# A change to a kernel

A Trainium2 kernel in raw Bass. Each change is traced through the code before it is run; then its result is given, and at the end why.

## The inputs

From the reference program:

~~~python
D_MODEL = 1024
BATCH = 1
SEQ = 256
DEPTH = 1
DEC_BATCH = 1
DEC_SEQ = 2048
PAST_LEN = 128
N_ATTN_HEADS = 4
QK_DIM = 64
V_DIM = 2 * QK_DIM
ATTN_WIDTH = N_ATTN_HEADS * V_DIM
QK_WIDTH = N_ATTN_HEADS * 2 * QK_DIM
N_FOURIER_GROUPS = 4
FOURIER_GROUP_DIM = 128
FOURIER_WIDTH = N_FOURIER_GROUPS * FOURIER_GROUP_DIM
MIX_WIDTH = ATTN_WIDTH + FOURIER_WIDTH
IN_WIDTH = 2 * QK_WIDTH + ATTN_WIDTH + FOURIER_WIDTH
D_FF = -(-8 * D_MODEL // (3 * 256)) * 256
ROPE_THETA = 10000.0
Q_BLOCK = 128
LN_EPS = 1e-5
ALPHA = (2 * DEPTH) ** 0.25
BETA = (8 * DEPTH) ** -0.25
N_MOD = 6
kernel_name = 'hymba_fnet_diffattn_deepnorm_encoder'
_drawn_inputs = setup_inputs
def setup_inputs(seed: int = 0) -> dict:
    key = jax.random.key(seed)
    ks = jax.random.split(key, 24)
    nrm = lambda k, shape, s: jax.random.normal(k, shape, jnp.float32) * s
    w_in = nrm(ks[4], (DEPTH, D_MODEL, IN_WIDTH), D_MODEL ** -0.5)
    v_scale = jnp.concatenate([jnp.ones((2 * QK_WIDTH,), jnp.float32),
                               jnp.full((ATTN_WIDTH,), BETA, jnp.float32),
                               jnp.ones((FOURIER_WIDTH,), jnp.float32)])
    w_in = w_in * v_scale
    return {
        'x_prompt': nrm(ks[0], (BATCH, SEQ, D_MODEL), 1.0),
        'x_sample': nrm(ks[1], (DEC_BATCH, DEC_SEQ, D_MODEL), 1.0),
        'c_prompt': nrm(ks[2], (BATCH, D_MODEL), 1.0),
        'c_sample': nrm(ks[3], (DEC_BATCH, D_MODEL), 1.0),
        'w_ada': nrm(ks[5], (DEPTH, D_MODEL, N_MOD * D_MODEL), 0.1 * D_MODEL ** -0.5),
        'b_ada': nrm(ks[6], (DEPTH, N_MOD * D_MODEL), 0.01),
        'w_in': w_in,
        'lambda_q1': nrm(ks[7], (DEPTH, QK_DIM), 0.1),
        'lambda_k1': nrm(ks[8], (DEPTH, QK_DIM), 0.1),
        'lambda_q2': nrm(ks[9], (DEPTH, QK_DIM), 0.1),
        'lambda_k2': nrm(ks[10], (DEPTH, QK_DIM), 0.1),
        'subln_g': 1.0 + nrm(ks[11], (DEPTH, V_DIM), 0.02),
        'w_fourier': nrm(ks[12], (DEPTH, N_FOURIER_GROUPS, FOURIER_GROUP_DIM, FOURIER_GROUP_DIM), FOURIER_GROUP_DIM ** -0.5),
        'w_out': nrm(ks[13], (DEPTH, MIX_WIDTH, D_MODEL), BETA * MIX_WIDTH ** -0.5),
        'ln1_g': 1.0 + nrm(ks[14], (DEPTH, D_MODEL), 0.02),
        'ln1_b': nrm(ks[15], (DEPTH, D_MODEL), 0.02),
        'w_gate': nrm(ks[16], (DEPTH, D_MODEL, D_FF), BETA * D_MODEL ** -0.5),
        'w_up': nrm(ks[17], (DEPTH, D_MODEL, D_FF), BETA * D_MODEL ** -0.5),
        'w_down': nrm(ks[18], (DEPTH, D_FF, D_MODEL), BETA * D_FF ** -0.5),
        'ln2_g': 1.0 + nrm(ks[19], (DEPTH, D_MODEL), 0.02),
        'ln2_b': nrm(ks[20], (DEPTH, D_MODEL), 0.02),
    }
def setup_inputs(seed=0):
    import zlib
    import numpy as np
    out = dict(_drawn_inputs(seed))
    spreads = {}
    factors = {'lambda_q1': 31.712,
     'lambda_k1': 49.64,
     'lambda_q2': 24.467,
     'lambda_k2': 38.392,
     'subln_g': 61.69,
     'ln1_g': 23.651,
     'ln1_b': 23.459,
     'ln2_g': 23.545,
     'ln2_b': 24.214,
     'w_gate': 4.852,
     'w_up': 4.733,
     'w_down': 4.731}
    for name, (base, spread) in spreads.items():
        noise = np.random.default_rng([zlib.crc32(name.encode()), seed]).standard_normal(out[name].shape)
        drawn = base * np.exp(spread * noise) if base else spread * noise
        out[name] = __import__('jax').numpy.asarray(drawn.astype(out[name].dtype))
    for name, factor in factors.items():
        out[name] = (out[name] * factor).astype(out[name].dtype)
    return out
~~~

## The kernel

This version passes the check below. Parts that the changes do not touch are left out, as marked.

~~~python
from contextlib import ExitStack
import math
import concourse.bass as bass
from concourse import mybir
F32 = mybir.dt.float32
F32R = mybir.dt.float32r
ALU = mybir.AluOpType
ACT = mybir.ActivationFunctionType
AX_X = mybir.AxisListType.X
P = 128
D = 1024
KD = D // P
PROMPT, SAMPLE = 256, 2048
PT, ST = PROMPT // P, SAMPLE // P
NT = PT + ST
HEADS, QK, MAPS = 4, 64, 2
GROUPS = 4
WIDTH = 2048
# ... lines 19 to 24 left out
LAMBDA_INIT = 0.8 - 0.6
BLOCK_TILES = 6
SH1, SC1, G1, SH2, SC2, G2 = range(6)
# ... lines 28 to 32 left out
    def sb(self, name, shape, dt=F32):
        return self.ctx.enter_context(self.nc.sbuf_tensor(f"{self.tag}_{name}", shape, dt))
    def ps(self, name, shape, dt=F32):
        return self.ctx.enter_context(self.nc.psum_tensor(f"{self.tag}_{name}", shape, dt))
    def sem(self, name):
        self.sems.append(self.nc.alloc_semaphore(f"{self.tag}_{name}"))
        return self.sems[-1]
# ... lines 40 to 67 left out
LATER = (SH2 * D, SC2 * D, G1 * D, G2 * D)
def project(nc, keep, x, cT, w_ada, b_ada, lam_in, mod_rows, w_in, w_hi, rope, qs_d, ks_d, v_d, up_d, fold_d, b0_d, mid_d, q_landed, k_first, stored):
    with ExitStack() as ctx:
        s = Scope(nc, ctx, "proj")
        NCH = 4
        w_lo = s.sb("w_lo", [P, KD, WIDTH], F32R)
        x_in = s.sb("x_in", [P, 2, D])
        h_raw = s.sb("h_raw", [P, KD, P])
        h_hi, h_lo = s.sb("h_hi", [P, 2, KD, P], F32R), s.sb("h_lo", [P, 2, KD, P], F32R)
        rot = s.sb("rot", [P, 2, 2, QK])
        stats, mv = s.sb("stats", [P, 2, 2, 6]), s.sb("mv", [P, 2, 4])
        pair = keep["ahead"]
        turned = s.sb("turned", [P, 2, 2, 512])
        u = s.sb("u", [P, 4, 512])
        ada = s.sb("ada", [P, KD // 2, 512])
        work = s.sb("work", [P, 4, 512])
        part_sum, mid, v_out = work[:, 0:2, :], work[:, 2, :], work[:, 3, :]
# ... lines 85 to 92 stand in the diff
        exp_bits = s.sb("exp_bits", [1, 2], mybir.dt.int32)
        tp = s.ps("tp", [P, KD, P])
# ... lines 95 to 120 stand in the diff
        turned_done, qk_out = s.sem("turned_done"), s.sem("qk_out")
        qk_tp_done, qkhi_done, qklo_done = s.sem("qk_tp_done"), s.sem("qkhi_done"), s.sem("qklo_done")
        v_done, u_done = s.sem("v_done"), s.sem("u_done")
        qk_stored, v_stored, up_stored, fold_stored, mid_stored, gates_stored = stored
        plus_done, minus_done = s.sem("plus_done"), s.sem("minus_done")
        even_done, odd_done, mid_done = s.sem("even_done"), s.sem("odd_done"), s.sem("mid_done")
# ... lines 127 to 139 stand in the diff
            return 16 * (4 * k + 1)
        @block.sync
        def _(sp):
            def load_ada(u):
                if u:
                    sp.wait_ge(half_done, u)
                else:
                    sp.wait_ge(ada_w_used, KD)
                part = LATER[u // 4] + u // 2 % 2 * 512
                rows = slice(u % 2 * (D // 2), (u % 2 + 1) * (D // 2))
                sp.dma_start(ada[:], w_ada[rows, part:part + 512].rearrange("(k p) c -> p k c", p=P)).then_inc(ada_landed, 16)
# ... lines 151 to 156 left out
            def load_attention():
                sp.wait_ge(qk_stored, 64 * ST)
                sp.wait_ge(chunk_done[0], NT)
                for i in range(4):
                    for part in range(2):
                        at = 4 * (i // 2) + i % 2 * 2
                        keys = slice(PROMPT + i % 2 * D, PROMPT + (i % 2 + 1) * D)
                        sp.dma_start(w_hi[part * QK:(part + 1) * QK, at:at + 2, 0:512].bitcast(F32),
                                     ks_d[0, part, i // 2][:, keys].rearrange("c (q t) -> c q t", q=2)).then_inc(k_first[i], 16)
                sp.wait_ge(chunk_done[1], NT)
                load_queries(sp, w_hi, qs_d, 0, q_landed)
            def store_qk(t):
                sp.wait_ge(qklo_done, t + 1)
                cols = slice(ORDER[t] * P, (ORDER[t] + 1) * P)
                for n, dram in ((0, qs_d), (1, ks_d)):
                    for part, tile in ((0, qk_hi), (1, qk_lo)):
                        sp.dma_start(dram[:, part].rearrange("h m c t -> (m c) h t")[:, :, cols],
                                     tile[:, n, :, :].bitcast(F32)).then_inc(qk_stored, 16)
            def store_gates():
                sp.wait_ge(gates_out, 1)
                for n in range(2):
                    for r in range(2):
                        sp.dma_start(mod_rows[r, LATER[2 + n]:LATER[2 + n] + D].rearrange("(k j) -> k j", j=P),
                                     gate_rows[(2 * n + r) * KD:(2 * n + r + 1) * KD, :]).then_inc(gates_stored, 16)
            def store_fold(k):
                sp.wait_ge(odd_done, k + 1)
                sp.wait_ge(mid_done, k + 1)
                for part in range(4):
                    sp.dma_start(fold_d[part, k], u[:, part, :]).then_inc(fold_stored, 16)
# ... lines 186 to 195 stand in the diff
                place, landed, _ = raw_piece(n)
                sp.dma_start(place, w_in[k * P:(k + 1) * P, at]).then_inc(landed, 16)
            sp.dma_start(c_in[:], cT).then_inc(c_landed, 16)
            pieces = 0
            for i in range(KD):
                if i >= RING:
                    sp.wait_ge(ada_w_used, i - RING + 1)
                for half in range(2):
# ... lines 204 to 225 stand in the diff
                piece(n)
                if n == 3 * KD:
# ... lines 228 to 253 left out
        def _(act):
            def split_h(t):
# ... lines 256 to 258 left out
                nc.scalar.activation(h_hi[:, t % 2, :, :], h_raw[:], ACT.Copy).then_inc(hhi_done, 1)
            def split_qk(t):
# ... lines 261 to 263 left out
                nc.scalar.activation(qk_hi[:], qk_tp[:], ACT.Copy).then_inc(qkhi_done, 1)
            def split_w(n):
                k, at = w_in_piece(n)
                place, landed, use = raw_piece(n)
                act.wait_ge(landed, 16 * use)
# ... lines 269 to 281 stand in the diff
                    split_h(t + 1)
                if t == 0:
                    for n in range(SPLIT_AHEAD, PIECES):
                        split_w(n)
# ... lines 286 to 289 left out
                nc.scalar.activation(v_out[:], acc[:, 2, :], ACT.Copy).then_inc(v_done, 1)
# ... lines 291 to 295 left out
                nc.scalar.activation(u[:, t % 4, :], acc[:, 3, :], ACT.Copy).then_inc(u_done, 1)
        @block.gpsimd
        def _(pool):
# ... lines 299 to 301 left out
            def split_l(t):
                pool.wait_ge(hhi_done, t + 1)
                if t >= 2:
                    pool.wait_ge(chunk_done[3], t - 1)
                nc.gpsimd.tensor_tensor(h_lo[:, t % 2, :, :], h_raw[:], h_hi[:, t % 2, :, :].bitcast(F32),
                                        ALU.subtract).then_inc(hlo_done, 1)
            def differences(k):
                pool.wait_ge(u_done, 4 * (k + 1))
                if k == 0:
                    pool.wait_ge(w_lo_done, PIECES)
                if k:
                    pool.wait_ge(fold_stored, folds(k))
                nc.gpsimd.tensor_tensor(pair[:, 1::2, :], u[:, 0::2, :], u[:, 1::2, :], ALU.subtract).then_inc(minus_done, 1)
            def fold_odd(k):
                pool.wait_ge(minus_done, k + 1)
                pool.wait_ge(plus_done, k + 1)
                nc.gpsimd.tensor_tensor(u[:, 2, :], pair[:, 1, :], pair[:, 3, :], ALU.subtract)
                nc.gpsimd.tensor_tensor(u[:, 3, :], pair[:, 1, :], pair[:, 3, :], ALU.add).then_inc(odd_done, 1)
# ... lines 320 to 323 left out
                else:
                    nc.gpsimd.tensor_copy(mid[:], u[:, 0, :])
                    pool.drain()
                    for part, row in ((0, 0), (2, 1), (3, 3)):
                        ins = nc.gpsimd.tensor_copy(u[0:1, part, :], pair[0:1, row, :])
                    ins.then_inc(mid_done, 1)
# ... lines 330 to 339 stand in the diff
                    rstd(t + 1)
                if t and t % 4 == 0:
# ... lines 342 to 348 left out
                for c in (0, 1):
                    pool.wait_ge(turned_done, 2 * t + c + 1)
                    nc.gpsimd.tensor_tensor(turned[:, c, 0, :], turned[:, c, 0, :], turned[:, c, 1, :], ALU.add).then_inc(qk_out, 1)
        @block.tensor
        def _(pe):
            def transposes(t):
                pe.wait_ge(xn_done, t + 1)
                if t:
                    pe.wait_ge(h_done, t)
                if t >= 2 and closes_sum(t - 2):
                    pe.wait_ge(sums_taken, (t - 2) // 2)
# ... lines 360 to 370 stand in the diff
                if t:
                    pe.wait_ge(qklo_done, t)
                for n in range(2 * HEADS):
                    m = nc.tensor.transpose(qk_tp[:, n // HEADS, n % HEADS, :], turned[:, n // HEADS, 0, n % HEADS * P:(n % HEADS + 1) * P],
                                            keep["ident"][:])
                m.then_inc(qk_tp_done, 1)
            def add_partitions(t):
                pe.wait_ge(half_done, t)
                pe.wait_ge(h_done, min(t + 2, NT))
                for n in range(4):
                    for r in range(2):
                        m = nc.tensor.matmul(tp[:, 0, 2 * n + r:2 * n + r + 1], part_sum[:, r, n * P:(n + 1) * P], keep["ones"][:, 0:1],
                                             start=True, stop=True)
                m.then_inc(sums_done, 1)
# ... lines 385 to 411 stand in the diff
                for c in range(4):
                    if t and c < 2:
# ... lines 414 to 430 stand in the diff
                                            keep["ident"][:]).then_inc(gates_turned, 1)
                    if c == 1 and closes_sum(t):
# ... lines 433 to 436 left out
        def _(dve):
            half = QK // 2
            def norm(t):
                slot = t % 2
                dve.wait_ge(x_landed[slot], 16 * (t // 2 + 1))
                for i in range(2):
                    nc.vector.bn_stats(stats[:, slot, i, :], x_in[:, slot, i * 512:(i + 1) * 512])
                dve.drain()
                nc.vector.bn_aggr(mv[:, slot, 0:2], stats[:, slot, :, :])
                dve.drain()
                nc.vector.tensor_scalar(mv[:, slot, 2:3], mv[:, slot, 1:2], EPS, None, ALU.add).then_inc(var_done, 1)
                dve.wait_ge(rstd_done, t + 1)
                nc.vector.tensor_scalar(x_in[:, slot, :], x_in[:, slot, :], mv[:, slot, 0:1], mv[:, slot, 3:4],
                                        ALU.subtract, ALU.mult).then_inc(xn_done, 1)
            def modulate(t):
                g = 1 if t < ST else 0
                dve.wait_ge(tp_done, t + 1)
                if t:
                    dve.wait_ge(hlo_done, t)
# ... lines 456 to 462 stand in the diff
                slot = t % 2
                dve.wait_ge(chunk_done[c], t + 1)
                if c == 0:
                    dve.wait_ge(rot_landed[slot], 16 * (t // 2 + 1))
                src = acc[:, c, :].rearrange("p (m d) -> p m d", d=QK)
                direct = turned[:, c, 0, :].rearrange("p (m d) -> p m d", d=QK)
                cross = turned[:, c, 1, :].rearrange("p (m d) -> p m d", d=QK)
                def table(which, a, b):
                    return rot[:, slot, which, a:b].unsqueeze(1).to_broadcast([P, 8, b - a])
# ... lines 472 to 475 left out
            def split_qk(t):
                dve.wait_ge(qkhi_done, t + 1)
                nc.vector.tensor_tensor(qk_lo[:], qk_tp[:], qk_hi[:].bitcast(F32), ALU.subtract).then_inc(qklo_done, 1)
            def fold_even(k):
# ... lines 480 to 482 left out
                nc.vector.tensor_tensor(pair[:, 0::2, :], u[:, 0::2, :], u[:, 1::2, :], ALU.add).then_inc(plus_done, 1)
                dve.wait_ge(plus_done, k + 1)
                dve.wait_ge(minus_done, k + 1)
                nc.vector.tensor_tensor(u[:, 0, :], pair[:, 0, :], pair[:, 2, :], ALU.add)
                nc.vector.tensor_tensor(u[:, 1, :], pair[:, 0, :], pair[:, 2, :], ALU.subtract).then_inc(even_done, 1)
            def add_rows(u):
# ... lines 489 to 491 left out
                for i in range(KD // 2):
                    k = u % 2 * (KD // 2) + i
                    for r in range(2):
                        if k == 0:
                            ins = nc.vector.tensor_scalar(part_sum[:, r, :], ada[:, i, :], c_silu[:, k, r:r + 1], None, ALU.mult)
                        else:
                            ins = nc.vector.scalar_tensor_tensor(part_sum[:, r, :], ada[:, i, :], c_silu[:, k, r:r + 1],
# ... lines 499 to 502 left out
            def take_sums(n):
                dve.wait_ge(sums_done, n + 1)
                at = slice(4 * (n % 2), 4 * (n % 2) + 4)
                out = (keep["mod"][:, (2 + n // 2) * KD:(3 + n // 2) * KD, :][:, at, :] if n < 4
                       else gate_cols[:, n // 2 - 2, :, at].rearrange("p r k -> p k r"))
                nc.vector.scalar_tensor_tensor(out, tp[:, 0, 0:8].rearrange("p (k r) -> p k r", r=2), 0.0 if n < 2 else 1.0,
                                               bias[:, 4 * n:4 * n + 4].unsqueeze(2).to_broadcast([P, 4, 2]),
                                               ALU.add, ALU.add).then_inc(sums_taken, 1)
            def split_w(n):
                k, at = w_in_piece(n)
# ... lines 513 to 535 stand in the diff
            dve.drain()
            exponential(nc, dve, lam_s[:, 2:4], lam_s[:, 0:2], exp_work, exp_bits[:])
            nc.vector.tensor_tensor(lam_s[:, 4:5], lam_s[:, 3:4], lam_s[:, 2:3], ALU.subtract)
# ... lines 539 to 553 stand in the diff
                    norm(t + 1)
                if 0 < t <= HALVES:
                    add_rows(t - 1)
                if t + 1 < NT:
                    modulate(t + 1)
# ... lines 559 to 578 stand in the diff
                    dve.wait_ge(qk_tp_done, t)
# ... lines 580 to 588 stand in the diff
            split_qk(NT - 1)
SAMPLE_STEPS = HEADS * ST
# ... lines 591 to 613 left out
def ring_order():
    place = {}
    for N in range(LAST_STEP):
        C = N - 2
        for g in range(4):
            for m in quads_with(turned_in, N) if g == 1 else ():
                place["y", m] = len(place)
# ... lines 621 to 629 left out
def load_queries(sp, w_hi, qs_d, m, landed):
    head, pair = divmod(m, ST // 2)
    cols = slice(PROMPT + pair * 2 * P, PROMPT + (pair + 1) * 2 * P)
    for form in range(2):
        for part in range(2):
            rows = slice((part ^ form) * QK, (part ^ form) * QK + QK)
            i = 4 * (m % 2) + 2 * form
            sp.dma_start(w_hi[rows, i:i + MAPS, 512:768].bitcast(F32),
                         qs_d[head, part].rearrange("m c t -> c m t")[:, :, cols]).then_inc(landed[m % 2], 16)
def attention(nc, keep, w_hi, q_landed, k_first, left, qs_d, ks_d, v_d, att_d, ahead, up_d, tab_p, w_f, chan):
    with ExitStack() as ctx:
# ... lines 641 to 643 left out
        place = ring_order()
# ... lines 645 to 702 left out
        def _(sp):
# ... lines 704 to 718 left out
            def load_prompt():
                sp.wait_ge(s_done, half_place(ST * 3, 0, 0))
                for part in range(2):
                    for form in range(2):
                        rows = slice((part ^ form) * QK, (part ^ form) * QK + QK)
# ... lines 724 to 731 left out
            for part in range(2):
                rows = slice(part * QK, (part + 1) * QK)
                for mp in range(MAPS):
                    sp.dma_start(k_p[rows, mp].bitcast(F32), ks_d[:, part, mp].rearrange("h c t -> c h t")[:, :, 0:PROMPT]).then_inc(p_landed, 16)
            for N in range(LAST_STEP + 1):
# ... lines 737 to 753 left out
                for m in quads_with(lambda m: turned_in(m) + 3, N):
                    sp.wait_ge(*split_of(m))
                    for part, tile in ((0, f_hi), (1, f_lo)):
# ... lines 757 to 761 left out
                        else:
                            head, quarter = divmod(m, ST // 4)
                            cols = slice(PROMPT + quarter * 512, PROMPT + (quarter + 1) * 512)
                            sp.dma_start(att_d[part, head][:, cols], src).then_inc(stored[m % 2], 16)
# ... lines 766 to 769 left out
        def _(pe):
# ... lines 771 to 799 left out
            def turn(key, tiles):
                if place[key]:
                    pe.wait_ge(ring_read, place[key])
                for i, tile in enumerate(tiles):
                    m = nc.tensor.transpose(ring[:, i, :], tile, keep["ident"][:])
# ... lines 805 to 811 left out
            def sum_values(m, chunk):
                if chunk == 0:
                    N = last_of(m)
                    pe.wait_ge(ring_read, place[N, w_items(N) - 1] + 1)
# ... lines 816 to 851 left out
        def _(act):
            def take(key):
                act.wait_ge(ring_full, place[key] + 1)
            def store_weights(C, item):
# ... lines 856 to 865 left out
                nc.scalar.activation(dst, src, ACT.Copy).then_inc(ring_read, 1)
            def exponential(N, mp, h):
# ... lines 868 to 872 left out
                bias = peak[:, N % 2, mp, 4:8]
                if is_prompt(N):
                    act.wait_ge(bound_done, quad_of(N) - 1)
                    for i in range(4):
                        cols = slice(i * PROMPT, (i + 1) * PROMPT)
# ... lines 878 to 883 left out
            for N in range(LAST_STEP):
                C = N - 2
                for g in range(4):
                    for m in quads_with(turned_in, N) if g == 0 else ():
                        act.wait_ge(sum_done, m + 1)
                        if m >= 2:
                            act.wait_ge(ring_full, place["y", m - 2] + 1)
                        nc.scalar.activation(o_sum[:, m % 2, :], o[:], ACT.Copy).then_inc(osum_done, 1)
                    for m in quads_with(turned_in, N) if g == 1 else ():
# ... lines 893 to 895 left out
                        nc.scalar.activation(y[:, m % 2, :, :], ring[:], ACT.Copy, scale=keep["lam_scale"][:, 0:1]).then_inc(ring_read, 1)
                    for m in quads_with(lambda m: turned_in(m) + 2, N) if g == 3 else ():
# ... lines 898 to 900 left out
                        nc.scalar.activation(f_raw[:, m % 2, :], ring[:], ACT.Copy, scale=keep["subln_g"][:, 0:1]).then_inc(ring_read, 1)
# ... lines 902 to 907 left out
        def _(pool):
# ... lines 909 to 914 left out
                nc.gpsimd.tensor_tensor(scaled[:], total[:, m % 2, 0, :], keep["lam_scale"][:].to_broadcast([P, 4]), ALU.mult)
# ... lines 916 to 920 left out
            def squares(m):
                pool.wait_ge(ring_read, place["y", m] + 1)
# ... lines 923 to 925 left out
            def rescale(m):
# ... lines 927 to 932 left out
                if m >= 2:
                    pool.wait_ge(ring_full, place["z", m - 2] + 1)
                nc.gpsimd.tensor_tensor(z[:, slot], y[:, slot], rstd[:, slot].unsqueeze(2).to_broadcast([P, 4, P]),
                                        ALU.mult).then_inc(zs_done, 1)
            def split_out(m):
                pool.wait_ge(ring_read, place["z", m] + 1)
# ... lines 939 to 956 left out
        def _(dve):
# ... lines 958 to 975 left out
            def ratios(B):
# ... lines 977 to 981 left out
                    nc.vector.scalar_tensor_tensor(ratio[:, slot, 0:4], ratio[:, slot, 4:8], keep["neg_lam"][:, 0:1],
                                                   total[:, m % 2, 0, :], ALU.mult, ALU.mult).then_inc(ratio_done, 1)
                else:
# ... lines 985 to 991 left out
                    nc.vector.tensor_scalar(ratio[:, slot, 0:1], ratio[:, slot, 4:5], at_b[:, 0:1],
                                            keep["neg_lam"][:, 0:1], ALU.mult, ALU.mult).then_inc(ratio_done, 1)
# ... lines 994 to 1003 left out
            def variance(m):
                slot = m % 2
                if is_late(m):
                    dve.wait_ge(ring_read, place["y", m] + 1)
# ... lines 1008 to 1020 left out
            def split_out(m):
                dve.wait_ge(ring_read, place["z", m] + 1)
# ... lines 1023 to 1052 left out
OPERANDS = 7
# ... lines 1054 to 1062 left out
def fourier_to_end(nc, keep, ahead, x, fold_d, b0_d, mid_d, up_d, tab_p, tab_s, signs, att_d, w_out, mod_rows, ln1_g, ln1_b, x1_d, h7_d,
                   a_d, dn7_d, out_d, w_gu, w_dn, ln2_g, ln2_b, y):
    with ExitStack() as ctx:
# ... lines 1066 to 1104 left out
        acc = bank[:, 4:8, :].rearrange("p (s c) n -> p s c n", s=2)
        tp = bank[:, 0:2, :].rearrange("p b (k q) -> p (b k) q", q=P)
# ... lines 1107 to 1138 left out
        w_hi, w_lo = cut(0, 512, "j", j=OPERANDS), cut(3584, 512, "j", j=OPERANDS)
# ... lines 1140 to 1158 left out
        A_AT = (10240, 17408, 27648, 9216, 32768, 20480, 22528)
        W_FREE = ((0, 0, 0, 2), (0, 0, 0, 4), (2, 2, 1, 6), (2, 3, 3, 7), (4, 4, 4, 3), (5, 5, 6, 5), (7, 7, 7, 7))
        A_FREE = (0, 1, 2, 3, 5, 6, 7)
        PIECES = [(c, p, t) for c, ts in ((0, (0, 1, 2, 3)), (1, (0, 1, 2)), (2, (3,)), (2, (0, 1, 2))) for p in range(OPERANDS) for t in ts]
# ... lines 1163 to 1176 left out
        hhi_done, hlo_pool, hlo_dve = s.sem("hhi_done"), s.sem("hlo_pool"), s.sem("hlo_dve")
# ... lines 1178 to 1220 left out
        def h_hi(b, j):
            return h_places[h_place(b, j)][0]
        def h_lo(b, j):
# ... lines 1224 to 1257 left out
        def a2(p, u):
            hi, lo = (rounded[:, at:at + 512].rearrange("p (t z) -> p t z", z=P) for at in (A_AT[p], A_AT[p] + 512))
# ... lines 1260 to 1323 left out
        def _(sp):
# ... lines 1325 to 1590 left out
            pieces = 4 * OPERANDS
# ... lines 1592 to 1615 left out
        def _(act):
# ... lines 1617 to 1649 left out
            def modulate(t):
# ... lines 1651 to 1655 left out
                for k in range(KD):
                    m = nc.scalar.activation(h2[:, t % 2, k, :], tp[:, k, :], ACT.Identity,
                                             bias=keep["mod"][:, 2 * KD + k, g:g + 1],
                                             scale=keep["mod"][:, 3 * KD + k, g:g + 1])
                m.then_inc(h2_done, 1)
            def moments1(t):
                rows, at = x1[:, t % 2, :], mv1[:, 1, t % 2, :]
# ... lines 1663 to 1678 left out
            def split_w(F, j):
                if j == 0:
                    act.wait_ge(*raw_ready(F))
                if j == 1:
                    act.wait_ge(wsum_done, 2 * F + 1)
                if j == 6:
                    act.wait_ge(wsum_done, 2 * F + 2)
                if F:
                    act.wait_ge(prod_done, OPERANDS * (F - 1) + j + 1)
                else:
                    act.wait_ge(mixed, GROUPS * 5)
                nc.scalar.activation(w_hi[:, j, :], operand(F, j), ACT.Copy).then_inc(whi_done, 1)
# ... lines 1691 to 1865 left out
        def _(pool):
# ... lines 1867 to 1901 left out
            def split_w(F, j):
                pool.wait_ge(whi_done, OPERANDS * F + j + 1)
                nc.gpsimd.tensor_tensor(w_lo[:, j, :], operand(F, j), w_hi[:, j, :].bitcast(F32), ALU.subtract).then_inc(wlo_done, 1)
            def split_h(b, j):
                for q in range(PAIRS):
# ... lines 1907 to 1911 left out
                    cols = slice(q * P, (q + 1) * P)
                    nc.gpsimd.tensor_tensor(h_lo(b, j)[:, :, cols], src, h_hi(b, j)[:, :, cols].bitcast(F32), ALU.subtract).then_inc(hlo_pool, 1)
            def split_piece(m):
                c, p, t = PIECES[m]
                pool.wait_ge(w2hi_done, m + 1)
                hi, lo = w2(p, t)
                nc.gpsimd.tensor_tensor(lo, stage[:, m % STAGE, :], hi.bitcast(F32), ALU.subtract).then_inc(w2lo_pool, 1)
            def split_a2(u, p):
                pool.wait_ge(a2hi_done, OPERANDS * u + p + 1)
                hi, lo = a2(p, u)
# ... lines 1922 to 2005 left out
        def _(pe):
            def sums(i):
# ... lines 2008 to 2020 left out
                for g in range(GROUPS):
                    if part == 0 and k == 0 and g >= 2:
                        pe.wait_ge((midlo_done, mid_out)[g - 2], 1)
                    rows = slice(g * P, (g + 1) * P)
# ... lines 2025 to 2036 left out
            def channels(dst, tr, g, hi, lo, start, stop):
                rows = slice(g * P, (g + 1) * P)
# ... lines 2039 to 2041 left out
            def mix_channels(part):
                for g in range(GROUPS):
                    pe.wait_ge(slo_done, GROUPS * (part + 1) + g + 1)
                    if part == PROMPT_SET:
                        for tr in range(2):
                            cols = slice(tr * PROMPT, (tr + 1) * PROMPT)
# ... lines 2048 to 2063 left out
            def products(t, half):
                slot = t % 2
                if half == 0:
                    pe.wait_ge(m_landed[slot], 32 * (t // 2 + 1))
                    if t < 2:
                        pe.wait_ge(direct_done, 2 * GROUPS)
                    else:
                        pe.wait_ge(gated1, t - 1)
                else:
                    pe.wait_ge(mlo_done, t + 1)
                for k in range(4 * half, 4 * half + 4):
                    if t == 0:
                        pe.wait_ge(wo_lo_done, k + 1)
                    for c in range(2):
                        cols = slice(c * 512, (c + 1) * 512)
                        dst = acc[:, slot, c, :]
                        nc.tensor.matmul(dst, m_hi[:, slot, k, :], wo_hi[:, k, cols], start=(k == 0), stop=False)
                        nc.tensor.matmul(dst, m_hi[:, slot, k, :], wo_lo[:, k, cols], start=False, stop=False)
                        m = nc.tensor.matmul(dst, m_lo[:, slot, k, :], wo_hi[:, k, cols], start=False, stop=(k == KD - 1))
                    if t == NT - 1 and k < KD - 1:
                        m.then_inc(wo_used, 1)
                if half:
                    m.then_inc(acc_done, 1)
# ... lines 2087 to 2093 left out
                    m = nc.tensor.transpose(tp[:, k, :], x1_n[:, k * P:(k + 1) * P], keep["ident"][:])
# ... lines 2095 to 2118 left out
            def phase(b, part, F):
                for j in range(OPERANDS):
# ... lines 2121 to 2135 left out
                    for k in range(4):
                        cols = slice(k * P, (k + 1) * P)
# ... lines 2138 to 2141 left out
            def unit(u):
                c, n = pass_of(u), pairs_in(u)
                for p in range(OPERANDS):
# ... lines 2145 to 2151 left out
                    hi, lo = a2(p, u)
# ... lines 2153 to 2165 left out
        def _(dve):
# ... lines 2167 to 2261 left out
            def split_h(b, j):
                for q in on_vector(b, j):
# ... lines 2264 to 2266 left out
                    cols = slice(q * P, (q + 1) * P)
# ... lines 2268 to 2306 left out
            def split_piece(m):
                c, p, t = PIECES[m]
                dve.wait_ge(w2hi_done, m + 1)
                hi, lo = w2(p, t)
# ... lines 2311 to 2352 left out
            def join_half(u, c, d):
# ... lines 2354 to 2357 left out
                cols = slice(d * 512, (d + 1) * 512)
# ... lines 2359 to 2532 left out
        keep = {
            "ident": s.sb("ident", [P, P]), "ones": s.sb("ones", [P, P]), "minus_half": s.sb("minus_half", [P, 1]),
            "mod": s.sb("mod", [P, 32, 2]), "neg_lam": s.sb("neg_lam", [P, 4]), "lam_scale": s.sb("lam_scale", [P, 1]),
            "signs": s.sb("signs", [P, 2]), "signs_in": a["signs"][1:2, 0:2 * P].rearrange("o (p c) -> (o p) c", c=2),
            "subln": s.sb("subln", [P, 1]), "subln_g": s.sb("subln_g", [P, 1]),
            "ident_in": a["ident"], "subln_in": a["subln_g"],
# ... lines 2539 to 2542 left out
        w_hi = held.sb("w_hi", [P, KD, WIDTH], F32R)
# ... lines 2544 to 2557 left out
    rows = np.stack([n, n + SAMPLE // 2, mirror, mirror + SAMPLE // 2])
# ... lines 2559 to 2614 left out
~~~

## The check

Each version is built for the chip and then run in the instruction-level simulator with its race detector on. The run must end, and the outputs must be finite and agree with the reference within bounds. A version can fail by a data race, a semaphore race, a deadlock, NaN or inf, wrong values, a read of memory that it has not written, or a refusal by the build. The simulator fills memory that was never written with NaN and refuses most reads of bytes that still belong to an earlier tile.

## Change 1, to the kernel above

~~~diff
--- before.py
+++ after.py
@@ -85,8 +85,8 @@
         qk_hi = s.sb("qk_hi", [P, 2, HEADS, P], F32R)
         qk_lo = s.sb("qk_lo", [P, 2, HEADS, P], F32R)
         gate_cols = s.sb("gate_cols", [P, 2, 2, KD])
-        gate_rows = s.sb("gate_rows", [4 * KD, P])
-        bias = s.sb("bias", [P, 4 * KD])
+        gate_rows = s.sb("gate_rows", [6 * KD, P])
+        bias = s.sb("bias", [P, 6 * KD])
         c_in, c_silu = s.sb("c_in", [P, KD, 2]), s.sb("c_silu", [P, KD, 2])
         lam_s = s.sb("lam_s", [1, 8])
         exp_work = s.sb("exp_work", [1, 4, 2])
@@ -95,26 +95,24 @@
         acc = s.ps("acc", [P, 4, 512])
         qk_tp = s.ps("qk_tp", [P, 2, HEADS, P])
         wa = [tile[:].rearrange(form).rearrange("p (h c) -> p h c", h=2) for tile, form in (
-            (ada, "p k c -> p (k c)"), (turned, "p a b c -> p (a b c)"), (u, "p k c -> p (k c)"))]
+            (turned, "p a b c -> p (a b c)"), (u, "p k c -> p (k c)"), (ada, "p k c -> p (k c)"))]
         RING = len(wa)
-        rows = work[0:2].rearrange("r k c -> r (k c)")
         b_rows = gate_rows
         lam_v = h_raw[0:1, 0:2, :].rearrange("o a (b c) -> o (a b) c", c=QK)
         lam_p = h_raw[0:1, 2, :].rearrange("o (b c) -> o b c", c=QK)
-        cols = qk_tp[:, 0, 0, 0:4 * KD].rearrange("p (n r) -> p n r", r=2)
-        bias_tp = qk_tp[:, 0, 1, 0:4 * KD]
+        by_k = acc[:, 3, 0:4 * KD * KD].rearrange("p (k n r) -> p k n r", k=KD, r=2)
+        bias_tp = qk_tp[:, 0, 1, 0:6 * KD]
         lamb = qk_tp[:, 1, 0, 0:1]
         c_landed, in_landed, bias_landed = s.sem("c_landed"), s.sem("in_landed"), s.sem("bias_landed")
         silu_done, lam_diff, lamb_done = s.sem("silu_done"), s.sem("lam_diff"), s.sem("lamb_done")
         ada_w_landed = [s.sem(f"ada_w_landed{i}") for i in range(RING)]
-        ada_w_used, bank_done, rows_done = s.sem("ada_w_used"), s.sem("bank_done"), s.sem("rows_done")
-        cols_done, bias_turned = s.sem("cols_done"), s.sem("bias_turned")
+        ada_w_used, bias_turned = s.sem("ada_w_used"), s.sem("bias_turned")
         x_landed = [s.sem("x_landed0"), s.sem("x_landed1")]
         rot_landed = [s.sem("rot_landed0"), s.sem("rot_landed1")]
         var_done, rstd_done, xn_done, tp_done = s.sem("var_done"), s.sem("rstd_done"), s.sem("xn_done"), s.sem("tp_done")
         h_done, hhi_done, hlo_done = s.sem("h_done"), s.sem("hhi_done"), s.sem("hlo_done")
         h_half, hhi_half, hlo_half = s.sem("h_half"), s.sem("hhi_half"), s.sem("hlo_half")
-        w_landed = [s.sem(f"w_landed{i}") for i in range(8)]
+        w_landed = [s.sem(f"w_landed{i}") for i in range(12)]
         w_hi_done, w_lo_done = s.sem("w_hi_done"), s.sem("w_lo_done")
         PIECES = 4 * KD
         chunk_done = [s.sem(f"chunk{c}_done") for c in range(4)]
@@ -127,13 +125,14 @@
         ada_landed, half_done, sums_done, sums_taken = s.sem("ada_landed"), s.sem("half_done"), s.sem("sums_done"), s.sem("sums_taken")
         gates_turned, gates_out = s.sem("gates_turned"), s.sem("gates_out")
         HALVES = 4 * len(LATER)
-        SPLIT_AHEAD, NARROW = 18, 12
+        EARLY, SPLIT_AHEAD, FIRST = 6, 18, 2
         ORDER = list(range(PT, NT)) + list(range(PT))
         block = ctx.enter_context(nc.Block())
         def raw_piece(n):
-            i = n % 4 if n < NARROW else (n - NARROW) % 8
-            use = n // 4 + 1 if n < NARROW else (n - NARROW) // 8 + 1 + (NARROW // 4 if i < 4 else 0)
-            return (pair[:, i, :] if i < 4 else turned[:, i // 2 % 2, i % 2, :]), w_landed[i], use
+            i = 8 + n % 4 if n < 8 else (n - 8) % 12
+            use = n // 4 + 1 if n < 8 else (n - 8) // 12 + 1 + (2 if i >= 8 else 0)
+            place = turned[:, i // 2, i % 2, :] if i < 4 else u[:, i - 4, :] if i < 8 else pair[:, i - 8, :]
+            return place, w_landed[i], use
         def closes_sum(t):
             return 2 <= t <= HALVES and t % 2 == 0
         def folds(k):
@@ -186,10 +185,10 @@
                 if k == 0:
                     sp.dma_start(b0_d, pair[0:1, 2, :]).then_inc(fold_stored, 16)
             def piece(n):
-                if n >= NARROW + 8:
-                    sp.wait_ge(w_lo_done, n - 7)
-                elif n >= NARROW + 4:
-                    sp.wait_ge(ada_w_used, KD)
+                if n >= 16:
+                    sp.wait_ge(w_lo_done, n - 11)
+                elif n >= 8:
+                    sp.wait_ge(ada_w_used, KD - 1 if n < 12 else KD)
                 elif n >= 4:
                     sp.wait_ge(w_lo_done, n - 3)
                 k, at = w_in_piece(n)
@@ -204,22 +203,20 @@
                     part = (SH1, SC1)[half] * D
                     sp.dma_start(wa[i % RING][:, half, :], w_ada[i * P:(i + 1) * P, part:part + D]).then_inc(ada_w_landed[i % RING], 16)
                 if i == 1:
-                    for r in range(2):
-                        sp.dma_start(rows[r:r + 1, :], b_ada[:, SH1 * D:(SC1 + 1) * D]).then_inc(in_landed, 16)
                     sp.dma_start(lam_v, lam_in).then_inc(in_landed, 16)
                     sp.dma_start(keep["ident"][:], keep["ident_in"]).then_inc(in_landed, 16)
                     sp.dma_start(keep["subln"][:], keep["subln_in"]).then_inc(in_landed, 16)
                     sp.dma_start(keep["signs"][:], keep["signs_in"]).then_inc(in_landed, 16)
                 if i in (2, 3):
                     sp.dma_start(x_in[:, i - 2, :], x[ORDER[i - 2]]).then_inc(x_landed[i - 2], 16)
-                if i == 4:
-                    for n, part in enumerate(LATER):
+                if i == 3:
+                    for n, part in enumerate(LATER + (SH1 * D, SC1 * D)):
                         sp.dma_start(b_rows[n * KD:(n + 1) * KD, :],
                                      b_ada[0, part:part + D].rearrange("(k j) -> k j", j=P)).then_inc(bias_landed, 16)
                 if i == 5:
                     for t in range(2):
                         sp.dma_start(rot[:, t, :, :], rope[ORDER[t]]).then_inc(rot_landed[t], 16)
-                for n in range(pieces, pieces + (0, 0, 1, 2, 2, 2, 2, 1)[i]):
+                for n in range(pieces, pieces + (0, 0, 0, 1, 1, 2, 2, 0)[i]):
                     piece(n)
                     pieces = n + 1
             for n in range(pieces, PIECES):
@@ -269,13 +266,15 @@
                 nc.scalar.activation(w_hi[:, k, at], place, ACT.Copy).then_inc(w_hi_done, 1)
             act.wait_ge(c_landed, 16)
             nc.scalar.activation(c_silu[:], c_in[:], ACT.Silu).then_inc(silu_done, 1)
-            for n in range(10):
+            for n in range(EARLY):
                 split_w(n)
             act.wait_ge(h_half, 1)
-            nc.scalar.activation(h_hi[:, 0, 0:KD // 2, :], h_raw[:, 0:KD // 2, :], ACT.Copy).then_inc(hhi_half, 1)
+            nc.scalar.activation(h_hi[:, 0, 0:FIRST, :], h_raw[:, 0:FIRST, :], ACT.Copy).then_inc(hhi_half, 1)
+            for n in range(EARLY, EARLY + 2):
+                split_w(n)
             act.wait_ge(h_done, 1)
-            nc.scalar.activation(h_hi[:, 0, KD // 2:, :], h_raw[:, KD // 2:, :], ACT.Copy).then_inc(hhi_done, 1)
-            for n in range(10, SPLIT_AHEAD):
+            nc.scalar.activation(h_hi[:, 0, FIRST:, :], h_raw[:, FIRST:, :], ACT.Copy).then_inc(hhi_done, 1)
+            for n in range(EARLY + 2, SPLIT_AHEAD):
                 split_w(n)
             for t in range(NT):
                 if t + 1 < NT:
@@ -330,10 +329,10 @@
             rstd(0)
             rstd(1)
             pool.wait_ge(hhi_half, 1)
-            nc.gpsimd.tensor_tensor(h_lo[:, 0, 0:KD // 2, :], h_raw[:, 0:KD // 2, :], h_hi[:, 0, 0:KD // 2, :].bitcast(F32),
+            nc.gpsimd.tensor_tensor(h_lo[:, 0, 0:FIRST, :], h_raw[:, 0:FIRST, :], h_hi[:, 0, 0:FIRST, :].bitcast(F32),
                                     ALU.subtract).then_inc(hlo_half, 1)
             pool.wait_ge(hhi_done, 1)
-            nc.gpsimd.tensor_tensor(h_lo[:, 0, KD // 2:, :], h_raw[:, KD // 2:, :], h_hi[:, 0, KD // 2:, :].bitcast(F32),
+            nc.gpsimd.tensor_tensor(h_lo[:, 0, FIRST:, :], h_raw[:, FIRST:, :], h_hi[:, 0, FIRST:, :].bitcast(F32),
                                     ALU.subtract).then_inc(hlo_done, 1)
             for t in range(NT):
                 if 1 < t < NT - 1:
@@ -360,11 +359,12 @@
                 for k in range(KD):
                     m = nc.tensor.transpose(tp[:, k, :], x_in[:, t % 2, k * P:(k + 1) * P], keep["ident"][:])
                 m.then_inc(tp_done, 1)
-            def products(c, k, slot):
+            def high_products(c, k, slot):
                 cols = slice(c * 512, (c + 1) * 512)
                 nc.tensor.matmul(acc[:, c, :], h_hi[:, slot, k, :], w_hi[:, k, cols], start=(k == 0), stop=False)
                 nc.tensor.matmul(acc[:, c, :], h_hi[:, slot, k, :], w_lo[:, k, cols], start=False, stop=False)
-                return nc.tensor.matmul(acc[:, c, :], h_lo[:, slot, k, :], w_hi[:, k, cols], start=False,
+            def low_product(c, k, slot):
+                return nc.tensor.matmul(acc[:, c, :], h_lo[:, slot, k, :], w_hi[:, k, c * 512:(c + 1) * 512], start=False,
                                         stop=(k == KD - 1))
             def turn_qk(t):
                 pe.wait_ge(qk_out, 2 * t + 2)
@@ -385,27 +385,20 @@
             pe.wait_ge(silu_done, 1)
             for i in range(KD):
                 pe.wait_ge(ada_w_landed[i % RING], 32 * (i // RING + 1))
-                for n in range(NCH):
-                    m = nc.tensor.matmul(acc[0:2, n, :], c_silu[:, i, :], wa[i % RING][:, n // 2, n % 2 * 512:(n % 2 + 1) * 512],
-                                         start=(i == 0), stop=(i == KD - 1))
-                    if i == KD - 1 and n < NCH - 1:
-                        m.then_inc(bank_done, 1)
+                for n in range(2 * KD):
+                    m = nc.tensor.matmul(by_k[:, i, n, :], wa[i % RING][:, n // KD, n % KD * P:(n % KD + 1) * P], c_silu[:, i, :],
+                                         start=True, stop=True)
                 m.then_inc(ada_w_used, 1)
-                if i == 4:
-                    pe.wait_ge(in_landed, 16 * 6)
+                if i == KD - 1:
                     transposes(0)
                 if i == 5:
+                    pe.wait_ge(in_landed, 16 * 4)
                     pe.wait_ge(lam_diff, 1)
                     nc.tensor.matmul(lamb, keep["ones"][0:1, :], lam_s[:, 5:6], start=True, stop=True).then_inc(lamb_done, 1)
                     pe.wait_ge(bias_landed, 64)
-                    nc.tensor.transpose(bias_tp, b_rows[:], keep["ident"][0:4 * KD, 0:4 * KD]).then_inc(bias_turned, 1)
-            pe.wait_ge(rows_done, NCH)
-            for n in range(2 * KD):
-                m = nc.tensor.transpose(cols[:, n, :], rows[:, n * P:(n + 1) * P], keep["ident"][0:2, 0:2])
-            m.then_inc(cols_done, 1)
-            pe.wait_ge(hlo_half, 1)
+                    nc.tensor.transpose(bias_tp, b_rows[:], keep["ident"][0:6 * KD, 0:6 * KD]).then_inc(bias_turned, 1)
             for t in range(NT):
-                if 0 < t < NT - 1:
+                if 1 < t < NT - 1:
                     transposes(t + 1)
                 if t:
                     pe.wait_ge(hlo_done, t + 1)
@@ -414,17 +407,26 @@
                         pe.wait_ge(turned_done, 2 * t + c - 1)
                     elif t:
                         pe.wait_ge((v_done, u_done)[c - 2], t)
-                    for k in range(KD):
-                        if t == 0:
-                            pe.wait_ge(w_lo_done, KD * c + k + 1)
-                            if c == 0 and k == KD // 2:
-                                pe.wait_ge(hlo_done, 1)
-                        m = products(c, k, t % 2)
+                    if t == 0 and c == 0:
+                        for ks, hi, lo in ((range(FIRST), hhi_half, hlo_half), (range(FIRST, KD), hhi_done, hlo_done)):
+                            pe.wait_ge(hi, 1)
+                            for k in ks:
+                                pe.wait_ge(w_lo_done, k + 1)
+                                high_products(c, k, t % 2)
+                            pe.wait_ge(lo, 1)
+                            for k in ks:
+                                m = low_product(c, k, t % 2)
+                    else:
+                        for k in range(KD):
+                            if t == 0:
+                                pe.wait_ge(w_lo_done, KD * c + k + 1)
+                            high_products(c, k, t % 2)
+                            m = low_product(c, k, t % 2)
                     m.then_inc(chunk_done[c], 1)
-                    if c == 0 and t == 0:
-                        transposes(1)
                     if c == 0 and t:
                         turn_qk(t - 1)
+                    if c == 0 and t < 2:
+                        transposes(t + 1)
                     if c == 0 and t == NT - 1:
                         pe.wait_ge(sums_taken, HALVES // 2)
                         nc.tensor.transpose(tp[0:4 * KD, 1, :], gate_cols[:].rearrange("p g r k -> p (g r k)"),
@@ -456,7 +458,7 @@
                 for k in range(KD):
                     ins = nc.vector.tensor_scalar(h_raw[:, k, :], tp[:, k, :], keep["mod"][:, KD + k, g:g + 1],
                                                   keep["mod"][:, k, g:g + 1], ALU.mult, ALU.add)
-                    if t == 0 and k == KD // 2 - 1:
+                    if t == 0 and k == FIRST - 1:
                         ins.then_inc(h_half, 1)
                 ins.then_inc(h_done, 1)
             def rotate(t, c):
@@ -513,23 +515,32 @@
                 dve.wait_ge(w_hi_done, n + 1)
                 nc.vector.tensor_tensor(w_lo[:, k, at], raw_piece(n)[0], w_hi[:, k, at].bitcast(F32),
                                         ALU.subtract).then_inc(w_lo_done, 1)
-            def add_bias():
-                for n in range(NCH):
-                    if n < NCH - 1:
-                        dve.wait_ge(bank_done, n + 1)
-                    else:
-                        dve.wait_ge(ada_w_used, KD)
-                    at = rows[:, n * 512:(n + 1) * 512]
-                    nc.vector.tensor_tensor(at, acc[0:2, n, :], at, ALU.add).then_inc(rows_done, 1)
+            def take_lambda():
+                dve.wait_ge(lamb_done, 1)
+                nc.vector.tensor_copy(keep["neg_lam"][:, 0:1], lamb)
+                dve.drain()
+                nc.vector.tensor_scalar(keep["neg_lam"][:, 1:2], keep["neg_lam"][:, 0:1], -1.0, None, ALU.mult)
+                dve.drain()
+                nc.vector.tensor_scalar(keep["neg_lam"][:, 2:3], keep["neg_lam"][:, 0:1], keep["neg_lam"][:, 1:2], 1.0,
+                                        ALU.max, ALU.max)
+                dve.drain()
+                nc.vector.reciprocal(keep["lam_scale"][:], keep["neg_lam"][:, 2:3])
+                nc.vector.tensor_scalar(keep["subln_g"][:], keep["subln"][:], 1.0 - LAMBDA_INIT, None, ALU.mult)
+            def take_bias():
+                dve.wait_ge(bias_turned, 1)
+                nc.vector.tensor_copy(bias[:, 0:5 * KD], bias_tp[:, 0:5 * KD])
+                nc.vector.tensor_scalar(bias[:, 5 * KD:], bias_tp[:, 5 * KD:], 1.0, None, ALU.add)
+                dve.drain()
             def take_cols():
-                dve.wait_ge(cols_done, 1)
-                for n in range(2):
-                    nc.vector.tensor_scalar(keep["mod"][:, n * KD:(n + 1) * KD, :], cols[:, n * KD:(n + 1) * KD, :],
-                                            1.0 if n % 2 else 0.0, None, ALU.add)
+                mod = keep["mod"][:, 0:2 * KD, :]
+                dve.wait_ge(ada_w_used, KD)
+                nc.vector.tensor_reduce(mod.rearrange("p n r -> p (n r)"), by_k.rearrange("p k n r -> p (n r) k"), AX_X, ALU.add)
+                dve.drain()
+                nc.vector.tensor_tensor(mod, mod, bias[:, 4 * KD:].unsqueeze(2).to_broadcast([P, 2 * KD, 2]), ALU.add)
                 dve.drain()
             nc.vector.memset(keep["ones"][:], 1.0)
             nc.vector.memset(keep["minus_half"][:], -0.5)
-            dve.wait_ge(in_landed, 16 * 6)
+            dve.wait_ge(in_landed, 16 * 4)
             nc.vector.tensor_tensor(lam_p, lam_v[:, 0:2, :], lam_v[:, 2:4, :], ALU.mult)
             dve.drain()
             nc.vector.tensor_reduce(lam_s[:, 0:2], lam_p, AX_X, ALU.add)
@@ -539,15 +550,16 @@
             dve.drain()
             nc.vector.tensor_scalar(lam_s[:, 5:6], lam_s[:, 4:5], -LAMBDA_INIT, None, ALU.add).then_inc(lam_diff, 1)
             norm(0)
-            for n in range(3):
+            split_w(0)
+            norm(1)
+            for n in range(1, EARLY - 1):
                 split_w(n)
-            norm(1)
-            for n in range(3, 10):
-                split_w(n)
-            add_bias()
+            take_lambda()
+            take_bias()
+            split_w(EARLY - 1)
             take_cols()
             modulate(0)
-            for n in range(10, SPLIT_AHEAD):
+            for n in range(EARLY, SPLIT_AHEAD):
                 split_w(n)
             for t in range(NT):
                 if 1 < t < NT - 1:
@@ -559,20 +571,6 @@
                 if t == 0:
                     for n in range(SPLIT_AHEAD, PIECES):
                         split_w(n)
-                        if n == PIECES - 5:
-                            norm(2)
-                    dve.wait_ge(bias_turned, 1)
-                    nc.vector.tensor_copy(bias[:], bias_tp)
-                    dve.wait_ge(lamb_done, 1)
-                    nc.vector.tensor_copy(keep["neg_lam"][:, 0:1], lamb)
-                    dve.drain()
-                    nc.vector.tensor_scalar(keep["neg_lam"][:, 1:2], keep["neg_lam"][:, 0:1], -1.0, None, ALU.mult)
-                    dve.drain()
-                    nc.vector.tensor_scalar(keep["neg_lam"][:, 2:3], keep["neg_lam"][:, 0:1], keep["neg_lam"][:, 1:2], 1.0,
-                                            ALU.max, ALU.max)
-                    dve.drain()
-                    nc.vector.reciprocal(keep["lam_scale"][:], keep["neg_lam"][:, 2:3])
-                    nc.vector.tensor_scalar(keep["subln_g"][:], keep["subln"][:], 1.0 - LAMBDA_INIT, None, ALU.mult)
                 if t and t % 4 == 0:
                     fold_even(t // 4 - 1)
                 if t:
@@ -580,9 +578,11 @@
                 rotate(t, 0)
                 if t:
                     split_qk(t - 1)
+                else:
+                    norm(2)
                 if t == NT - 1:
                     dve.wait_ge(gates_turned, 1)
-                    nc.vector.tensor_copy(gate_rows[:], tp[0:4 * KD, 1, :]).then_inc(gates_out, 1)
+                    nc.vector.tensor_copy(gate_rows[0:4 * KD, :], tp[0:4 * KD, 1, :]).then_inc(gates_out, 1)
                 rotate(t, 1)
                 if closes_sum(t):
                     take_sums(t // 2 - 1)
~~~

### Trace

1. The hunks, in order.
 - Buffers: `gate_rows` and `bias` grow from 32 to 48 (KD = 8).
 - Aliases and semaphores: ring `wa` is reordered to turned, u, ada; `rows` and `cols` go; `by_k` lies in `acc` bank 3; `bias_tp` grows to 48 columns; `bank_done`, `rows_done` and `cols_done` go; `w_landed` has 12 entries.
 - `raw_piece` is renumbered over `turned`, `u`, `pair`.
 - `piece` gets new waits.
 - SP startup: two `in_landed` DMAs go; bias DMAs move to `i == 3` and cover `LATER + (SH1 * D, SC1 * D)`; the piece schedule changes.
 - ACT and Pool: the first split is FIRST = 2 blocks.
 - PE: products are split in two; modulation matmuls become 16 per `i`, and the startup waits change.
 - DVE: `add_bias` goes, `take_lambda` and `take_bias` are new and `take_cols` is rewritten; `norm(2)` moves; the gate copy keeps to the first 4 * KD rows of the larger buffer.

2. Ring and piece slots. With RING = 3, i = 0, 3, 6 use `turned`, 1, 4, 7 use `u`, and 2, 5 use `ada`. Is a piece loaded over weights still in use? For n = 8 to 11, i = 0 to 3 lies in `turned` and the wait is `KD - 1` = 7, which follows PE's i = 6. For n = 12 to 15 the place is `u` and the wait is 8. n = 16 gives i = 8, `pair` row 0, last used by n = 4; `n - 11` = 5 is exactly that split done. n = 20 returns to n = 8's slot with a wait of 9. n = 28 returns to n = 16's slot with a wait of 17. The slots close.

3. Landing counts. n = 16 has use 0 + 1 + 2 = 3 (earlier uses 0 and 4), and n = 28 has use 4. n = 20 has use 2. Each slot has its own semaphore and its next DMA waits for the earlier split, so these counts are exact.

4. `in_landed`. The remaining DMAs are `lam_v`, `ident`, `subln` and `signs`: four, or 64. DVE and PE both wait for `16 * 4`. The removed `rows` loads account for the other two, so this agrees.

5. `by_k`. Size 4 * 8 * 8 = 256 fp32 columns = 8 * 16 * 2, within bank 3. Does `start=True` in a shared bank destroy earlier columns? The Trainium skill's PSUM page says `first_mm` clears bits, not data; each matmul is a complete group, so no partial sum is lost. The reduction over k happens on DVE after `dve.wait_ge(ada_w_used, KD)`. PE's next write of bank 3 is chunk 3 of t = 0, behind `hhi_half`, hence behind `h_half` from `modulate(0)`, which follows `take_cols`. One PSUM input per DVE instruction is kept. This closes.

6. Bias columns. DMA n = 4 is SH1, rows 32 to 39; n = 5 is SC1, rows 40 to 47. `take_bias` adds 1.0 to columns 40 to 47, and `by_k` orders n the same way, so SC1 receives the one. Indices agree.

7. Who orders those rows before their read? The writes are:
 `for n, part in enumerate(LATER + (SH1 * D, SC1 * D)):` with `.then_inc(bias_landed, 16)`.
 LATER has four entries, so six DMAs run and the full count is 96. The reader is
 `pe.wait_ge(bias_landed, 64)` followed by `nc.tensor.transpose(bias_tp, b_rows[:], ...)`, now over all 48 rows. The 64 was the exact total of four DMAs; the line is unchanged.

8. Does something else supply the missing 32? SP issues all six at i = 3 without a wait among them. PE at i = 5 has waited for `ada_w_landed[2]` at 64, whose weight DMAs were issued after the bias DMAs. The Trainium skill's DMA page says completion is not FIFO per issuing engine, and that nothing orders DMAs across the 16 engines; increments arrive one per engine. A later weight DMA landing does not make the wait at 64 count the increments of bias DMAs 4 and 5. `in_landed` covers other buffers. `lam_diff` follows from `in_landed`. No other `bias_landed` wait is printed on PE or DVE.

9. The consequences of 64 out of 96. Any mix of the six DMAs' increments can reach 64, even without the first four being complete. The wait can thus be met by different increments, which is the semaphore fault the skill describes for DMAs in flight on one semaphore. By itself that wait also does not show that rows 32 to 47 have landed before the transpose reads them. Both hang on the same line; the wait comes before the read.

10. Startup deadlock. SP's pieces 4 and 5 at i = 6 wait for `w_lo_done` 1 and 2. DVE does `split_w(0)` after `norm(0)` and `split_w(1)` after `norm(1)`; both x tiles were issued by i = 3 and pieces 0 and 1 by i = 4. ACT splits them after `c_silu`. `take_lambda` needs PE's i = 5, whose weights go out before piece 4's wait. No cycle appears.

11. First-tile products. PE waits for `hhi_half`, then w_lo 1 and 2, then `hlo_half`, `hhi_done`, w_lo 3 to 8, `hlo_done`. DVE has six splits done before `modulate(0)` and continues after it; ACT does 6 and 7 before `h_done`. Accumulation starts at k = 0 and stops at low k = 7, issued last. This closes.

12. `norm(2)` after `rotate(0, 0)` needs Pool's `rstd(2)`, whose call is in lines left out; Pool's printed `turned_done` loop comes last in its trip. The earlier version had `norm(2)` before both rotations, so that call had to precede the first `turned_done` wait, which the new place still satisfies. PE's `transposes(2)` at t = 1 follows `turn_qk(0)`, whose `qk_out` DVE and Pool can reach.

13. Weighing. Slots, indices, banks and startup order hold. The certain fault on every schedule is `bias_landed` waited at 64 while six unordered DMAs raise it to 96. The forecast is a semaphore race at that wait, with a data race on `gate_rows` as the nearest alternative report.

Verdict before the run: it fails with a semaphore race (chance of passing: 4 in 100).

### Result

The version failed with a semaphore race.

~~~text
SemaphoreRace: PE (I-1004) waits for semaphore $114 proj_bias_landed >= 64, which can be met by SP (I-68) (incremented it to 16), SP (I-69) (incremented it to 32), SP (I-70) (incremented it to 48), SP (I-71) (incremented it to 64) and also by SP (I-70) (incremented it to 48), SP (I-71) (incremented it to 64), SP (I-72) (incremented it to 80), SP (I-73) (incremented it to 96): on hardware the wait may pass after either.
~~~

## Trying a fix

Steps 7 to 9 already found this. The wait of I-1004 for `proj_bias_landed` >= 64 can be met by I-68 to I-71 or by increments reaching 96 through I-72 and I-73. The repair must count all six DMAs; `in_landed` at `16 * 4` already matches its four.

~~~diff
--- before.py
+++ after.py
@@ -396,5 +396,5 @@
                     pe.wait_ge(lam_diff, 1)
                     nc.tensor.matmul(lamb, keep["ones"][0:1, :], lam_s[:, 5:6], start=True, stop=True).then_inc(lamb_done, 1)
-                    pe.wait_ge(bias_landed, 64)
+                    pe.wait_ge(bias_landed, 96)
                     nc.tensor.transpose(bias_tp, b_rows[:], keep["ident"][0:6 * KD, 0:6 * KD]).then_inc(bias_turned, 1)
             for t in range(NT):
~~~

At 96 the wait counts every increment of the six DMAs, so none is left over, and all 48 rows of `b_rows` have landed before the transpose. SP issues all six at `i == 3` without needing PE's `i == 5`, so no deadlock arises. No size or slot changes. The remaining risk is a fault hidden behind the first report, mainly in left-out lines around `norm(2)`, `rstd(2)` and the new startup order; the printed counts close, so passing is likely. Chance of passing: 86 in 100.

The patched version failed with a data race.

~~~text
RaceCondition: Single-core race (core 0)
WRITE(proj_turned) without proper synchronization with prior op READ(proj_turned) which is DVE instruction #76, but this WRITE is only synchronized with DVE instructions through #75.
Prior Instruction I-3470 : DVE TensorTensor wait:S[proj_w_hi_done]>=21 out=[dt.float32r@proj_w_lo_set+9216:[[16384, 128], [1, 512]]] in=[dt.float32@proj_turned_set:[[2048, 128], [1, 512]], dt.float32@held_w_hi_set+9216:[[16384, 128], [1, 512]]] op=AluOpType.subtract  update:S[proj_w_lo_done]++1
Current Instruction I-3495 : DVE TensorTensor wait:S[proj_rot_landed0]>=16 out=[dt.float32@proj_turned_set:[[2048, 128], [1, 512]]] in=[dt.float32@proj_acc_set:[[2048, 128], [1, 512]], dt.float32@proj_rot_set:[[256, 128], [0, 8], [1, 64]]] op=AluOpType.mult 
~~~

### A second try, on top of the first

The first fault is gone; another it hid now shows. I-3470 is DVE `split_w(20)`: `w_hi_done` >= 21, offset 9216 = k 4, column 1024, and source `turned[:, 0, 0, :]`. I-3495 is DVE in `rotate(0, 0)`, overwriting that place. It is ordered only through DVE #75, while the read is #76. SP's piece 31 waits for `w_lo_done` 20, so `split_w(31)` proves splits 0 to 19 only; `chunk_done[0]` needs just 8. The change removed `norm(2)` and the lambda drains between the splits and `rotate`. Pieces 21 to 23 share the fault in the other `turned` places. A repair must finish all splits before the first rotation; one `dve.drain()` after the loop covers all four.

~~~diff
--- before.py
+++ after.py
@@ -572,4 +572,5 @@
                     for n in range(SPLIT_AHEAD, PIECES):
                         split_w(n)
+                    dve.drain()
                 if t and t % 4 == 0:
                     fold_even(t // 4 - 1)
~~~

The drain stands in the `t == 0` branch after the last `split_w`, so every DVE read of `turned` ends before either rotation writes it. It waits on no other engine and changes no count, so it adds no deadlock or space. `norm(2)` keeps its new place. ACT's reads of these places are already ordered by `w_hi_done`. A further hidden race in left-out lines remains possible but less likely. Chance of passing: 86 in 100.

The patched version passed the check.

The check passes. Both patches together cure both faults; the patched version was not run on a chip, and neither patch was passed alone. The drain restores an order that the race detector asks for. Splits 21 to 31 already stand between the reported read and the write on the same engine, and no run here shows that a chip would go wrong there. "Pieces 21 to 23 share the fault" is false: of the three, only piece 21 can. 22 and 23 lie in `turned[:, 1]`, and the drains of `norm(2)` precede `rotate(0, 1)`. So the repair did not need all splits finished.

## Why change 1 failed

The rule for the first fault comes from the DMA page of the Trainium skill: nothing orders DMAs across the 16 engines, so when several DMAs in flight share one semaphore, a wait on it by itself proves a transfer landed only if it needs that transfer's full increment. An equal DMA increment left uncounted here would be safe only when ordered after the wait or after the counted ones; neither holds. Before the change four DMAs made 64 the full count. Change 1 was not run on a chip.

The second fault follows another rule: the race detector asks for a drain, or a wait that proves the read finished, between a DVE read and a later overwrite of the same bytes by a DVE instruction that does not read them, although both are on one engine. Before the change the drains of `norm(2)` and of the lambda block stood before `rotate(0, 0)`, and `turned` held other pieces. The change renumbered the pieces, moved `norm(2)` behind that rotation and took the lambda drains to startup.

The trace in hindsight. The forecast was right. Step 7 decided it, by counting six DMAs against an unchanged 64; step 8 then found no other `bias_landed` wait printed. The slot, use and `in_landed` counts of steps 2 to 4 agree with the code.

The data race on `gate_rows` that step 13 named as an alternative was not reported, and the patched version, which waits for 96, does not have it. Step 12 rested partly on left-out Pool lines, and the passing run settles that startup order only for the simulator.

The trace never examined the drains that left the DVE stream between the last splits and `rotate(0, 0)`. Step 2 followed the slots of `turned` from piece to piece, but not to the rotation that writes them next, so step 13's word that the slots hold was too wide. The run after the first patch showed this second fault.

To carry over. When a change adds DMAs to a loop that shares one semaphore, recount the full total and compare it with every wait on that semaphore, including waits in lines the diff leaves unchanged. When it moves a block that holds drains, check what those drains ordered, and follow each reused buffer to its next writer.
